# A change to a kernel

A Trainium2 kernel in raw Bass for eight cores. Each change is traced through the code before it is run; then its result is given, and at the end why.

## The inputs

From the reference program:

~~~python
D_MODEL = 1024
BATCH = 8
SEQ = 8192
DEPTH = 1
EPS = 1e-6
D_FF = 2816
A_WIDTH = 1024
A_GROUPS = 8
A_GROUP_DIM = A_WIDTH // A_GROUPS
A_CHUNK = 128
B_HEADS = 4
B_KEY_DIM = D_MODEL // 2
B_VAL_DIM = D_MODEL
B_HEAD_K = B_KEY_DIM // B_HEADS
B_HEAD_V = B_VAL_DIM // B_HEADS
B_GATE_RANK = 16
B_GATE_TAU = 16.0
B_CHUNK = 64
IN_SIZES = (A_WIDTH, A_WIDTH,
            B_KEY_DIM, B_KEY_DIM,
            B_VAL_DIM, B_VAL_DIM,
            B_GATE_RANK,
            2 * D_MODEL)
D_IN = sum(IN_SIZES)
kernel_name = "hybrid_gmlp_gla_macaron_block"
def setup_inputs(seed: int = 0) -> dict:
    key = jax.random.key(seed)
    ks = iter(jax.random.split(key, 32))
    L = DEPTH
    def w(shape, fan_in):
        return jax.random.normal(next(ks), shape, jnp.float32) * fan_in ** -0.5
    def gain(shape):
        return 1.0 + 0.1 * jax.random.normal(next(ks), shape, jnp.float32)
    def small(shape, scale):
        return scale * jax.random.normal(next(ks), shape, jnp.float32)
    return {
        "x": jax.random.normal(next(ks), (BATCH, SEQ, D_MODEL), jnp.float32),
        "ffn1_norm": gain((L, D_MODEL)),
        "ffn1_w_in": w((L, D_MODEL, 2 * D_FF), D_MODEL),
        "ffn1_w_out": w((L, D_FF, D_MODEL), D_FF),
        "mix_norm": gain((L, D_MODEL)),
        "w_in": w((L, D_MODEL, D_IN), D_MODEL),
        "b_gate": small((L, 2 * D_MODEL), 0.1),
        "a_ln_gain": gain((L, A_WIDTH)),
        "a_ln_bias": small((L, A_WIDTH), 0.02),
        "a_w_s": w((L, A_GROUPS, A_CHUNK, A_CHUNK), A_CHUNK),
        "a_b_s": gain((L, A_GROUPS, A_CHUNK)),
        "b_w_alpha": w((L, B_GATE_RANK, B_KEY_DIM), B_GATE_RANK),
        "b_b_alpha": small((L, B_KEY_DIM), 0.5),
        "b_head_norm": gain((L, B_HEADS, B_HEAD_V)),
        "w_proj_a": w((L, A_WIDTH, D_MODEL), A_WIDTH),
        "w_proj_b": w((L, B_VAL_DIM, D_MODEL), B_VAL_DIM),
        "w_o": w((L, D_MODEL, D_MODEL), D_MODEL),
        "ffn2_norm": gain((L, D_MODEL)),
        "ffn2_w_in": w((L, D_MODEL, 2 * D_FF), D_MODEL),
        "ffn2_w_out": w((L, D_FF, D_MODEL), D_FF),
        "final_norm": gain((D_MODEL,)),
    }
~~~

## The kernel

This version passes the check below. Parts that the changes do not touch are left out, as marked.

~~~python
import numpy as np
from contextlib import ExitStack
import concourse.bass as bass
import concourse.mybir as mybir
from concourse.bass_utils import run_bass_kernel_spmd
F32 = mybir.dt.float32
BF16 = mybir.dt.bfloat16
AF = mybir.ActivationFunctionType
ALU = mybir.AluOpType
AX = mybir.AxisListType
D = 1024
DFF = 2816
# ... lines 13 to 24 left out
SHARED = {
    "v_setup": ("zero", "negh", "smask_1", "wm", "ws_part", "nba", "tabA", "t_zero", "ident", "hgh"),
    "v_norm": ("sums_read", "rs_part", "rs_moved", "rs_sum", "rs_spread", "rstd"),
    "v_first": ("in_scaled", "in_gated", "row_a_scaled", "row_a_out"),
# ... lines 29 to 75 left out
def write_program(nc, es, S, n_pass):
# ... lines 77 to 130 left out
    CN = {"F1": 0, "MX": 8, "F2": 16, "FIN": 24}
# ... lines 132 to 136 left out
    dcol = small[:, 32:48]
# ... lines 138 to 204 left out
    def tensor_program(e):
        held = [None] * 8
        turn = [0]
        def bank(mm, key, freed):
            b = turn[0] % 8
            turn[0] += 1
# ... lines 211 to 260 left out
        def row_a(m, blk):
            u = ("F1A", "f1o", m)
            W = weights(u)
            b = bank("row_a", (blk, m), ("row_a_out", blk, m))
# ... lines 265 to 278 left out
        def decay_alr(blk, hi):
            b = bank("alr_mm", (blk,), ("alr4", blk))
            e.wait_ge(*S.at("norm_h", "MX", blk, 7))
# ... lines 282 to 346 left out
        def mixer(p, hi):
            uk, uq = (p, "mw", MW["k"]), (p, "mw", MW["q"])
            W = weights(uk)
            for h in range(4):
                b = bank("k_mm", (p, h), ("k_dec", p, h))
                for kc in range(8):
                    if h == 0:
                        e.wait_ge(*S.at("norm_h", "MX", p, kc))
# ... lines 355 to 362 left out
            tok_pair(p, hi, 0, ("vb0", "vb1"), "vb_mm", "vb")
# ... lines 364 to 367 left out
            tok_pair(p, hi, 1, ("vb0", "vb1"), "vb_mm", "vb")
# ... lines 369 to 372 left out
            tok_pair(p, hi, 2, ("vb0", "vb1"), "vb_mm", "vb")
            kv(p, 1)
            scores(p, 3)
            tok_pair(p, hi, 3, ("vb0", "vb1"), "vb_mm", "vb")
            kv(p, 2)
            tok_pair(p, hi, 0, ("va0", "va1"), "va_mm", "va")
            kv(p, 3)
            for s in range(1, 4):
                tok_pair(p, hi, s, ("va0", "va1"), "va_mm", "va")
# ... lines 382 to 424 left out
        def decay(blk, hi, i):
            if i == 0:
                decay_alr(blk, hi)
            elif blk == 1:
                decay_heads(blk, (i - 1,))
            elif i == 1:
# ... lines 431 to 471 left out
        for _ in range(8):
# ... lines 473 to 498 left out
        for p in range(n_pass):
# ... lines 500 to 503 left out
            elif p == 1:
# ... lines 505 to 508 left out
            elif p < LAST:
# ... lines 510 to 536 left out
    def scalar_program(e):
        table = [None]
        turn = [0]
# ... lines 540 to 543 left out
        taken = [None] * 4
        def temp(what, key, freed):
            i = turn[0] % 4
            turn[0] += 1
            if taken[i]:
                e.wait_ge(*S.at(*taken[i]))
            taken[i] = freed
# ... lines 551 to 566 left out
        def silu_a(blk, c):
            tables("silu")
            i = S.get("tp", blk, c)
            e.wait_ge(*S.at("in_scaled", blk, c))
            e.activation(out=ta[:, i, :], in_=ta[:, i, :], func=AF.Silu).then_inc(*S.up("in_silu", blk, c))
        def decay_head(blk, h):
            t = temp("dec", (blk, h), ("scan", blk, h))
# ... lines 574 to 579 left out
        def decay_exp(blk, h):
            tables("exp")
            e.wait_ge(*S.at("scan", blk, h))
# ... lines 583 to 585 left out
        def vb(p, s, half):
            e.wait_ge(*S.at("vb_mm", p, s, half))
            e.copy(out=vbm[:, 2 * s + half, :], in_=ps[S.get("bank", "vb_mm", p, s, half)][:]).then_inc(
# ... lines 589 to 598 left out
        def va(p, s, half):
            tables("gelu")
            e.wait_ge(*S.at("va_mm", p, s, half))
            e.activation(out=Gv(s, half), in_=ps[S.get("bank", "va_mm", p, s, half)][:], func=AF.Gelu).then_inc(
# ... lines 603 to 607 left out
        def head_scale(p):
# ... lines 609 to 612 left out
            elif p:
# ... lines 614 to 616 left out
            e.wait_ge(*S.at("ss_ln", p))
            e.activation(out=rs[:], in_=rs[:], func=AF.Exp, scale=-0.5).then_inc(*S.up("ss_rs", p))
            e.wait_ge(*S.at("ss_rs", p))
            if p < 2:
                return
            e.dma_start(out=rs_d, in_=rs[0:128:32, :]).then_inc(*S.dma("rs_out", p))
        def head_copy(p, h):
            for q in range(2):
                ins = e.copy(out=rh(h)[32 * q:32 * q + 32, :], in_=rs[32 * h:32 * h + 32, :])
            ins.then_inc(*S.up("rh_s", p, h))
        def head_spread(p):
            e.wait_ge(*S.at("rs_out", p))
            e.dma_start(out=EEf[:, 2048:4096], in_=rs_d.rearrange("h n -> (h n)").partition_broadcast(128)).then_inc(
                *S.dma("rh", p))
        def r_tanh(p, t):
            tile = temp("r", (p, t), ("og", p, t))
            tables("gelu", "silu")
            e.wait_ge(*S.at("r_mm", p, t))
            e.activation(out=tile, in_=ps[S.get("bank", "r_mm", p, t)][:], func=AF.Tanh, scale=0.5).then_inc(
                *S.up("r_tanh", p, t))
        def u_gelu(p, m):
            t = temp("u", (p, m), ("u", p, m))
            tables("gelu")
            e.wait_ge(*S.at("u_mm", p, m))
            e.activation(out=t, in_=ps[S.get("bank", "u_mm", p, m)][:], func=AF.Gelu).then_inc(*S.up("u_gelu", p, m))
        def g_tanh(p, m, br):
            t = temp("g", (p, m, br), ("merged", p, m))
            tables("gelu", "silu")
            e.wait_ge(*S.at("g_mm", p, m, br))
            e.activation(out=t, in_=ps[S.get("bank", "g_mm", p, m, br)][:], func=AF.Tanh,
                         bias=bgh[:, 8 * br + m:8 * br + m + 1], scale=0.5).then_inc(*S.up("g_tanh", p, m, br))
        def silu(f, blk, c):
            t = temp("f", (f, blk, c), ("gated", f, blk, c))
            tables("silu")
            e.wait_ge(*S.at("fa_mm", f, blk, c))
            e.activation(out=t, in_=ps[S.get("bank", "fa_mm", f, blk, c)][:], func=AF.Silu).then_inc(
                *S.up("silu", f, blk, c))
        def norm_squares(kind, blk):
            for c in range(8):
                if kind == "F1":
                    ready = (f"x{buf(blk)}{c // 2}", blk)
                elif kind == "MX":
                    ready = ("row_a_out", blk, c) if blk < 3 else ("x_ffn", "F1", blk, c)
                elif kind == "F2":
                    ready = ("x_mix", blk, c)
                else:
                    ready = ("x_ffn", "F2", blk, c)
                square(kind, blk, c, ready)
                yield
        for c in range(8):
            e.wait_ge(*S.at(f"xp0{c}"))
            if c > 3:
                e.wait_ge(*S.at("sum0", c - 4))
            e.activation(out=ta[:, c % 4, :].bitcast(BF16)[:, 0:512], in_=X[0][:, c, :], func=AF.Square).then_inc(
                *S.up("sq0", c))
        tables("exp")
        e.wait_ge(*S.at("sum0", 7))
        e.activation(out=rstd[:], in_=ps[S.get("bank", "sum0")][:], func=AF.Ln, bias=eps_c, scale=1.0 / D).then_inc(
            *S.up("ln0"))
        e.wait_ge(*S.at("ln0"))
        e.activation(out=rstd[:], in_=rstd[:], func=AF.Exp, scale=-0.5).then_inc(*S.up("rstd0"))
        for c in range(3):
            square("F1A", 1, c, (f"xp1{c}",))
        silu_a(0, 0)
        silu_a(0, 1)
        for c in range(3, 8):
            square("F1A", 1, c, (f"xp1{c}",))
        silu_a(1, 0)
        silu_a(1, 1)
        for c in range(3):
            square("F1A", 2, c, (f"x2{c // 2}", 2))
        silu_a(0, 2)
        silu_a(0, 3)
        for c in range(3, 8):
            square("F1A", 2, c, (f"x2{c // 2}", 2))
        for blk, j in [(1, 1), (0, 2), (2, 0), (2, 1), (1, 2), (2, 2)] + \
                [(blk, j) for j in range(3, 11) for blk in range(3)]:
            silu_a(blk, 2 * j)
# ... lines 695 to 701 stand in the diff
            decay_exp(0, h)
# ... lines 703 to 710 stand in the diff
                e.wait_ge(*S.at("t_zero"))
            e.wait_ge(*S.at("q_dec", p, 0))
            e.copy(out=Sbf(0), in_=Tst[:].rearrange("p h n -> p (h n)")).then_inc(*S.up("sbf", p, 0, 3))
            vb(p, 0, 0)
# ... lines 715 to 730 stand in the diff
                va(p, s, 1)
            for t in range(8):
                o_square(p, t)
                r_tanh(p, t)
            head_scale(p)
            if p >= 2:
                fill = norm_squares("F1", p + 1) if not last else norm_squares("F2", p - 1)
            for m in range(8):
                if early and m < 4:
                    head_copy(p, m)
                u_gelu(p, m)
                if not early and m == 0:
                    head_spread(p)
            for m in range(8):
                g_tanh(p, m, 0)
                g_tanh(p, m, 1)
                next(fill, None)
                next(fill, None)
                if p == 0 and m >= 5:
                    decay_head(1, m - 5)
                    decay_exp(1, m - 5)
            if p == 0:
                decay_head(1, 3)
                decay_exp(1, 3)
                continue
            if p == 1:
                silu("F2", 0, 0)
                for c in range(1, NF):
                    silu("F2", 0, c)
                    if c == 1:
                        fill = norm_squares("MX", 2)
                    next(fill, None)
                    next(fill, None)
                nxt = 2
            elif not last:
                fill = norm_squares("F2", p - 1)
                for c in range(NF):
                    silu("F1", p + 1, c)
                    if c > 0:
                        next(fill, None)
                        next(fill, None)
                for _ in norm_squares("MX", p + 1):
                    pass
                for c in range(NF):
                    silu("F2", p - 1, c)
                nxt = p + 1
            else:
                fill = norm_squares("F2", p)
                silu("F2", p - 1, 0)
                for c in range(1, NF):
                    silu("F2", p - 1, c)
                    next(fill, None)
                    next(fill, None)
                for _ in norm_squares("FIN", p - 1):
                    pass
                for c in range(NF):
                    silu("F2", p, c)
                break
            fill = norm_squares("FIN", p - 1)
            next(fill)
            for h in range(4):
                decay_head(nxt, h)
                decay_exp(nxt, h)
                next(fill)
            for _ in fill:
                pass
        x = X[buf(LAST)]
        for m in range(4):
            square("END", LAST, m, ("x_ffn", "F2", LAST, m))
        for half in range(2):
            tk = slice(half * 256, half * 256 + 256)
            for m in range(4, 8):
                t = temp("end", (half, m), ("end_add", half, m))
                e.wait_ge(*S.at("x_end", half, m))
                e.activation(out=t[:, 0:256], in_=x[:, m, tk], func=AF.Square).then_inc(*S.up("end_square", half, m))
            tables("exp")
            e.wait_ge(*S.at("end_sum", half))
            e.activation(out=rstd[:, tk], in_=ps[S.get("bank", "end_sum", half)][:, 0:256], func=AF.Ln, bias=eps_c,
                         scale=1.0 / D).then_inc(*S.up("end_ln", half))
            e.wait_ge(*S.at("end_ln", half))
            e.activation(out=rstd[:, tk], in_=rstd[:, tk], func=AF.Exp, scale=-0.5).then_inc(*S.up("end_rstd", half))
    def vector_program(e):
        fill = [iter(())]
        norms = [0]
        tp = [0]
        def step(n=1):
            for _ in range(n):
                next(fill[0], None)
        def flush():
            for _ in fill[0]:
                pass
        def sq_add(kind, blk, c):
            e.wait_ge(*S.at("square", kind, blk, c))
            if c > 1:
                e.wait_ge(*S.at("sq_add", kind, blk, c - 1))
            e.tensor_tensor(out=acc[:], in0=acc[:], in1=tq[:, c % 2, :], op=ALU.add).then_inc(
                *S.up("sq_add", kind, blk, c))
        def sums_to_pool(kind, blk, t):
            n = norms[0]
            norms[0] += 1
            R = rq[:, 0:64]
            e.wait_ge(*S.at("sq_add", kind, blk, 7))
            e.transpose(out=t, in_=acc[:]).then_inc(*S.up("sums_read", n))
            e.wait_ge(*S.at("sums_read", n))
            e.tensor_reduce(out=R[:, 0:16], in_=t.rearrange("p (t n) -> p t n", t=16), axis=AX.X,
                            op=ALU.add).then_inc(*S.up("rs_part", n))
            e.wait_ge(*S.at("rs_part", n))
            for q in range(1, 4):
                ins = e.tensor_copy(out=R[0:32, 16 * q:16 * q + 16], in_=R[32 * q:32 * q + 32, 0:16])
            ins.then_inc(*S.up("rs_moved", n))
            e.wait_ge(*S.at("rs_moved", n))
            e.tensor_reduce(out=rq[0:32, 64:80], in_=R[0:32, :].rearrange("p (q t) -> p t q", q=4), axis=AX.X,
                            op=ALU.add).then_inc(*S.up("rs_sum", kind, blk))
        def scale_from_pool(kind, blk, t):
            e.wait_ge(*S.at("rs_pow", kind, blk))
            for q in range(1, 4):
                ins = e.tensor_copy(out=rq[32 * q:32 * q + 32, 64:80], in_=rq[0:32, 64:80])
            ins.then_inc(*S.up("rs_spread", kind, blk))
            e.wait_ge(*S.at("rs_spread", kind, blk))
            e.transpose(out=t.rearrange("p (t n) -> p t n", t=16),
                        in_=rq[:, 64:80].unsqueeze(2).to_broadcast([128, 16, 32])).then_inc(*S.up("rstd", kind, blk))
        def norm(kind, blk, hi=None):
            x = X[buf(blk)]
            for c in range(1, 8):
                sq_add(kind, blk, c)
                yield
            sums_to_pool(kind, blk, rstd[:])
            yield
            yield
            yield
            scale_from_pool(kind, blk, rstd[:])
            yield
            e.wait_ge(*S.at("rstd", kind, blk))
            for c in range(8):
                dst = x[:, c, :] if hi is None else H[hi][:, c, :]
                e.scalar_tensor_tensor(out=dst, in0=x[:, c, :], scalar=cols[:, CN[kind] + c:CN[kind] + c + 1],
                                       in1=rstd[:], op0=ALU.mult, op1=ALU.mult).then_inc(*S.up("norm_h", kind, blk, c))
                if hi is not None or c % 2:
                    yield
        def raw_h(blk, c, arrived):
            e.wait_ge(*S.at(*arrived))
            e.tensor_scalar(out=Hx[blk][:, c, :], in0=X[blk][:, c, :], scalar1=cols[:, c:c + 1], scalar2=None,
                            op0=ALU.mult).then_inc(*S.up("raw_h", blk, c))
        def cast_piece(j, c):
            e.wait_ge(*S.at(f"wf{c}", j))
            e.tensor_copy(out=ring[:, j, 512 * c:512 * c + 512], in_=EEf[:, 512 * c:512 * c + 512]).then_inc(
                *S.up("w_cast", j, c))
        def in_scale(blk, c):
            i = tp[0] % 4
            tp[0] += 1
            S.put(("tp", blk, c), i)
            e.wait_ge(*S.at("in_a", blk, c))
            e.tensor_tensor(out=ta[:, i, :], in0=ps[S.get("bank", "in_a", blk, c)][:], in1=rs0[blk],
                            op=ALU.mult).then_inc(*S.up("in_scaled", blk, c))
        def in_gate(blk, c):
            e.wait_ge(*S.at("in_silu", blk, c))
            e.wait_ge(*S.at("in_b", blk, c))
# ... lines 888 to 894 stand in the diff
                            op=ALU.mult).then_inc(*S.up("row_a_scaled", blk, m))
            e.wait_ge(*S.at("row_a_scaled", blk, m))
            e.scalar_tensor_tensor(out=X[blk][:, m, :], in0=ta[:, i, :], scalar=0.5, in1=X[blk][:, m, :],
                                   op0=ALU.mult, op1=ALU.add).then_inc(*S.up("row_a_out", blk, m))
        def alr_copy(blk):
            e.wait_ge(*S.at("alr_mm", blk))
            e.tensor_copy(out=alr4, in_=ps[S.get("bank", "alr_mm", blk)][:]).then_inc(*S.up("alr4", blk))
            e.wait_ge(*S.at("alr4", blk))
            e.tensor_tensor(out=alr4[0:32, :], in0=alr4[0:32, :], in1=alr4[32:64, :], op=ALU.add)
            e.tensor_tensor(out=alr4[64:96, :], in0=alr4[64:96, :], in1=alr4[96:128, :], op=ALU.add).then_inc(
                *S.up("alr2", blk))
            e.wait_ge(*S.at("alr2", blk))
            e.tensor_tensor(out=alr[0:32, :], in0=alr4[0:32, :], in1=alr4[64:96, :], op=ALU.add).then_inc(
                *S.up("alr1", blk))
            e.wait_ge(*S.at("alr1", blk))
            for h in range(1, 4):
                ins = e.tensor_copy(out=alr[32 * h:32 * h + 32, :], in_=alr[0:32, :])
            ins.then_inc(*S.up("alr", blk))
        def scan(blk, h):
            e.wait_ge(*S.at("dec_ln", blk, h))
            e.tensor_tensor_scan(out=E2(h), data0=smask[:], data1=ta[:, S.get("ta", "dec", blk, h), :], initial=0.0,
                                 op0=ALU.mult, op1=ALU.add).then_inc(*S.up("scan", blk, h))
        def chunk_decay(blk, h):
            e.wait_ge(*S.at("e1", blk, h))
            e.tensor_copy(out=dcol[:, 4 * h:4 * h + 4],
                          in_=E1(h).rearrange("p (s n) -> p s n", s=4)[:, :, 127]).then_inc(*S.up("dcol", blk, h))
        def x_row(done, mm, mmkey, dst):
            e.wait_ge(*S.at(mm, *mmkey))
            e.scalar_tensor_tensor(out=dst, in0=ps[S.get("bank", mm, *mmkey)][:], scalar=0.5, in1=dst,
                                   op0=ALU.mult, op1=ALU.add).then_inc(*S.up(*done))
        def gated(f, blk, c):
            e.wait_ge(*S.at("silu", f, blk, c))
            e.wait_ge(*S.at("fb_mm", f, blk, c))
            e.tensor_tensor(out=Bt[:, c, :], in0=ps[S.get("bank", "fb_mm", f, blk, c)][:],
                            in1=ta[:, S.get("ta", "f", f, blk, c), :], op=ALU.mult).then_inc(
                                *S.up("gated", f, blk, c))
        def score_mask(p, s):
            e.wait_ge(*S.at("sc_mm", p, s))
            e.tensor_tensor(out=scm(s).rearrange("p (h n) -> p h n", h=4),
                            in0=ps[S.get("bank", "sc_mm", p, s)][:].rearrange("p (h n) -> p h n", h=4),
                            in1=mask1[:].unsqueeze(1).to_broadcast([128, 4, 128]), op=ALU.mult).then_inc(
                                *S.up("scm", p, s))
        def state(p, s):
            for h in range(4):
                if h % 2 == 0:
                    e.wait_ge(*S.at("kv_mm", p, s, h // 2))
                e.wait_ge(*S.at("sbf", p, s, h if s else 3))
                sc = 1.0 if s == 0 else dcol[:, 4 * h + s - 1:4 * h + s]
                o = (h % 2) * 256
                e.scalar_tensor_tensor(out=Tst[:, h, :], in0=Tst[:, h, :], scalar=sc,
                                       in1=ps[S.get("bank", "kv_mm", p, s, h // 2)][:, o:o + 256],
                                       op0=ALU.mult, op1=ALU.add).then_inc(*S.up("t_new", p, s, h))
        def ln_stats(p, s):
            for half in range(2):
                e.wait_ge(*S.at("va", p, s, half))
                ins = e.bn_stats(out=bn6(s)[:, 6 * half:6 * half + 6], in_=Gv(s, half))
            ins.then_inc(*S.up("bn", p, s))
            e.wait_ge(*S.at("bn", p, s))
            e.bn_aggr(out=mv(s), in_=bn6(s)).then_inc(*S.up("mv", p, s))
        def ln_apply(p, s):
            e.wait_ge(*S.at("ln_pow", p, s))
            e.tensor_scalar(out=uT[:, :, tok(s)], in0=G2(s).rearrange("p (g n) -> p g n", g=8),
                            scalar1=mv(s)[:, 0:1], scalar2=mv(s)[:, 1:2], op0=ALU.subtract,
                            op1=ALU.mult).then_inc(*S.up("ln", p, s))
        def r_gated(p, t):
            tile = ta[:, S.get("ta", "r", p, t), :]
            e.wait_ge(*S.at("r_tanh", p, t))
            e.scalar_tensor_tensor(out=tile, in0=tile, scalar=1.0, in1=ps[S.get("bank", "r_mm", p, t)][:], op0=ALU.add,
                                   op1=ALU.mult).then_inc(*S.up("r_gated", p, t))
            e.wait_ge(*S.at("r_gated", p, t))
            e.wait_ge(*S.at("o_sq", p, t))
            e.wait_ge(*S.at("ln", p, t // 2))
            e.tensor_tensor(out=Gt(t), in0=ps[S.get("bank", "o_mm", p, t)][:], in1=tile, op=ALU.mult).then_inc(
                *S.up("og", p, t))
        def head_copies(p):
            e.wait_ge(*S.at("ss_rs", p))
            for h in range(4):
                for q in range(2, 4):
# ... lines 973 to 1007 left out
        def mix_rows(p):
            for m in range(8):
                x_row(("x_mix", p, m), "wo_mm", (p, m), X[buf(p)][:, m, :])
                step()
# ... lines 1012 to 1048 left out
        scale_from_pool("F1A", 2, rs0[2])
        e.wait_ge(*S.at("rstd", "F1A", 2))
        for blk, j in [(0, 2), (2, 0), (2, 1), (1, 2), (2, 2)] + [(blk, j) for j in range(3, 11) for blk in range(3)]:
            for c in (2 * j, 2 * j + 1):
                in_scale(blk, c)
                in_gate(blk, c)
        def constants():
            e.memset(smask[:], 1.0).then_inc(*S.up("smask_1"))
            e.wait_ge(*S.at("smask_1"))
            e.memset(smask[:].rearrange("p (s n) -> p s n", s=4)[:, :, 0:1], 0.0)
            e.wait_ge(*S.at("c_walr"))
            e.tensor_copy(out=walr[:].rearrange("p k n -> p (k n)"), in_=walr_st)
            e.wait_ge(*S.at("c_wal"))
            e.tensor_copy(out=wal4[:], in_=wal_st)
            e.wait_ge(*S.at("c_umask"))
            e.tensor_copy(out=mask1[:], in_=u_st)
            e.tensor_copy(out=ident[:, 0:1], in_=u_st[:, 0:1])
            e.tensor_tensor(out=ident[:, 1:128], in0=u_st[:, 1:128], in1=u_st[:, 0:127], op=ALU.subtract).then_inc(
                *S.up("ident"))
            e.tensor_scalar(out=hgh, in0=cols[:, CN_HG:CN_HG + 8], scalar1=0.5, scalar2=None, op0=ALU.mult).then_inc(
                *S.up("hgh"))
            e.tensor_scalar(out=bgh, in0=cols[:, CN_BG:CN_BG + 16], scalar1=0.5, scalar2=None, op0=ALU.mult)
            e.tensor_scalar(out=nba, in0=cols[:, CN_BA:CN_BA + 4], scalar1=-1.0, scalar2=None, op0=ALU.mult).then_inc(
                *S.up("nba"))
            yield
            e.wait_ge(*S.at("c_wst"))
            e.tensor_tensor(out=wm.rearrange("p (g n) -> p g n", g=8), in0=wst.rearrange("p (g n) -> p g n", g=8),
                            in1=u_st.unsqueeze(1).to_broadcast([128, 8, 128]), op=ALU.mult).then_inc(*S.up("wm", 0))
            e.wait_ge(*S.at("wm", 0))
            e.tensor_copy(out=WsTm[:].rearrange("p g n -> p (g n)"), in_=wm)
            for part in range(3):
                if part:
                    e.wait_ge(*S.at("wm", part))
                e.tensor_copy(out=ws_parts[part], in_=wm).then_inc(*S.up("ws_part", part))
                if part < 2:
                    e.wait_ge(*S.at("ws_part", part))
                    e.tensor_tensor(out=wm, in0=wm, in1=ws_parts[part], op=ALU.subtract).then_inc(
                        *S.up("wm", part + 1))
                yield
            e.wait_ge(*S.at("ws_sum"))
            e.wait_ge(*S.at("c_bs"))
            for g in range(8):
                ins = e.scalar_tensor_tensor(
                    out=tabA[:, g, :], in0=ps[S.get("bank", "ws_sum", g // 4)][:, (g % 4) * 128:(g % 4) * 128 + 128],
                    scalar=cols[:, CN_LB + g:CN_LB + g + 1], in1=tabA[:, g, :], op0=ALU.mult, op1=ALU.add)
            ins.then_inc(*S.up("tabA"))
            yield
        made = constants()
        for m in range(5):
            for blk in range(3):
                row_a(m, blk)
            next(made, None)
            if m > 0:
                sq_add("MX", 0, m)
        for m in (5, 6, 7):
            row_a(m, 0)
            sq_add("MX", 0, m)
        def rest(kind, blk, hi):
            x = X[buf(blk)]
            sums_to_pool(kind, blk, rstd[:])
            yield
            scale_from_pool(kind, blk, rstd[:])
            e.wait_ge(*S.at("rstd", kind, blk))
            yield
            for c in range(8):
                e.scalar_tensor_tensor(out=H[hi][:, c, :], in0=x[:, c, :],
                                       scalar=cols[:, CN[kind] + c:CN[kind] + c + 1], in1=rstd[:], op0=ALU.mult,
                                       op1=ALU.mult).then_inc(*S.up("norm_h", kind, blk, c))
            yield
        fill[0] = rest("MX", 0, 0)
        step()
        row_a(5, 1)
        step()
        step()
        row_a(5, 2)
        row_a(6, 1)
        row_a(6, 2)
        for _ in made:
# ... lines 1127 to 1138 stand in the diff
            if p == 0:
                fill[0] = norm("MX", 1, 1)
            elif p == 1:
                fill[0] = norm("F2", 0, 1 - hp)
            for h in range(4):
                e.wait_ge(*S.at("k_mm", p, h))
# ... lines 1145 to 1157 stand in the diff
            state(p, 0)
            score_mask(p, 2)
            step(2)
            state(p, 1)
# ... lines 1162 to 1168 stand in the diff
            for s in range(1, 4):
                step(2)
                ln_stats(p, s)
                ln_apply(p, s)
            flush()
            for t in range(8):
                r_gated(p, t)
            for m in range(8):
                spatial(p, m)
                if early and m == 0:
                    head_copies(p)
                u_gated(p, m)
                if m > 2:
                    o_scaled(p, m - 3)
            for t in range(5, 8):
                o_scaled(p, t)
            if p >= 2:
                fill[0] = norm("F1", p + 1, 1 - hp) if not last else norm("F2", p - 1, 1 - hp)
            for m in range(8):
                branch(p, m, 0)
                step(2)
                branch(p, m, 1)
                merge(p, m)
                step(2 if m > 3 else 0)
                if p == 0 and m == 3:
                    alr_copy(1)
                if p == 0 and m >= 5:
                    scan(1, m - 5)
                    chunk_decay(1, m - 5)
            flush()
            if p == 0:
                scan(1, 3)
                chunk_decay(1, 3)
                mix_rows(0)
                hp = 1
                continue
            if p == 1:
                gated("F2", 0, 0)
                mix_rows(1)
                fill[0] = norm("MX", 2, hp)
                for c in range(1, NF):
                    gated("F2", 0, c)
                    step(2)
                flush()
                prev, nxt, hn = 0, 2, hp
            elif not last:
                gated("F1", p + 1, 0)
                mix_rows(p)
                fill[0] = norm("F2", p - 1, hp)
                for c in range(1, NF):
                    gated("F1", p + 1, c)
                    step(2)
                flush()
                fill[0] = norm("MX", p + 1, 1 - hp)
                for m in range(8):
                    x_row(("x_ffn", "F1", p + 1, m), "row_mm", ("F1", p + 1, m), X[buf(p + 1)][:, m, :])
                    if m > 0:
                        step()
                for c in range(NF):
                    gated("F2", p - 1, c)
                    step(2)
                flush()
                prev, nxt = p - 1, p + 1
                hp = 1 - hp
            else:
                gated("F2", p - 1, 0)
                mix_rows(p)
                fill[0] = norm("F2", p, hp)
                for c in range(1, NF):
                    gated("F2", p - 1, c)
                    step(2)
                flush()
                fill[0] = norm("FIN", p - 1)
                for m in range(8):
                    x_row(("x_ffn", "F2", p - 1, m), "row_mm", ("F2", p - 1, m), X[buf(p - 1)][:, m, :])
                    if m > 0:
                        step()
                for c in range(NF):
                    gated("F2", p, c)
                    step(2)
                flush()
                break
            fill[0] = norm("FIN", prev)
            for m in range(8):
# ... lines 1253 to 1255 left out
                if 2 <= m <= 5:
                    scan(nxt, m - 2)
                    chunk_decay(nxt, m - 2)
                    step()
# ... lines 1260 to 1270 left out
                if m > 4:
                    end_add(e, half, m - 1)
            end_add(e, half, 7)
        for half in range(2):
            tk = slice(half * 256, half * 256 + 256)
            e.wait_ge(*S.at("end_rstd", half))
            for c in range(8):
                e.scalar_tensor_tensor(out=x[:, c, tk], in0=x[:, c, tk], scalar=cols[:, 24 + c:25 + c],
                                       in1=rstd[:, tk], op0=ALU.mult, op1=ALU.mult).then_inc(*S.up("end_h", half, c))
    def end_add(e, half, m):
        tk = slice(half * 256, half * 256 + 256)
        t = ta[:, S.get("ta", "end", half, m), 0:256]
        e.wait_ge(*S.at("end_square", half, m))
        if half == 0 and m == 4:
            e.wait_ge(*S.at("sq_add", "END", LAST, 3))
        if m > 4:
            e.wait_ge(*S.at("end_add", half, m - 1))
        if m < 7:
            e.tensor_tensor(out=acc[:, tk], in0=acc[:, tk], in1=t, op=ALU.add).then_inc(*S.up("end_add", half, m))
        else:
            ins = e.tensor_tensor(out=tq[:, half, :].bitcast(BF16)[:, 0:256], in0=acc[:, tk], in1=t, op=ALU.add)
            ins.then_inc(*S.up("end_add", half, 7))
            S.same(("end_sq", half), ("end_add", half, 7))
    def gpsimd_program(e):
        convs = [("mw", j) for j in range(20)] + [("f2i", j) for j in range(11)] + [("f2o", j) for j in range(8)]
        made = [0]
        def convert(n, *after):
            for _ in range(n):
                if made[0] == len(convs):
                    return
                i = made[0]
                kind, j = convs[i]
                made[0] += 1
                e.wait_ge(*S.at(*after))
                if i >= 8:
                    e.wait_ge(*S.at("cv", *convs[i - 8]))
                w = w_src[kind].shape[-1]
                ins = e.dma_start(out=w_scr[kind][j][:, 0:w], in_=w_src[kind][j])
                ins.then_inc(*S.dma(f"cv{i % 8}", i))
                S.same(("cv", kind, j), (f"cv{i % 8}", i))
        def cast_load(i):
            u = units[i]
            n = w_src[u[1]].shape[-1]
            s = i % NRING
            if i >= NRING:
                e.wait_ge(*S.at("unit", *units[i - NRING]))
                e.wait_ge(*S.at("kept", *units[i - NRING]))
            e.dma_start(out=ring[:, s, 0:n], in_=w_src[u[1]][u[2]]).then_inc(*S.dma(f"wc{s}", i))
            S.same(("w_in",) + u, (f"wc{s}", i))
        def row_scale(kind, blk):
            r = rq[0:32, 64:80]
            e.wait_ge(*S.at("rs_sum", kind, blk))
            e.tensor_scalar(out=r, in0=r, scalar1=1.0 / D, scalar2=EPS, op0=ALU.mult, op1=ALU.add).then_inc(
                *S.up("rs_mean", kind, blk))
            e.wait_ge(*S.at("rs_mean", kind, blk))
            e.tensor_tensor(out=r, in0=r, in1=negh[0:32, :], op=ALU.pow).then_inc(*S.up("rs_pow", kind, blk))
        def inv_sqrt(ap, add, n, ready, done):
            e.wait_ge(*S.at(*ready))
            e.tensor_scalar(out=ap, in0=ap, scalar1=add, scalar2=None, op0=ALU.add).then_inc(*S.up("var_eps", *done))
            e.wait_ge(*S.at("var_eps", *done))
            e.tensor_tensor(out=ap, in0=ap, in1=negh[:, 0:n], op=ALU.pow).then_inc(*S.up(*done))
        e.wait_ge(*S.at("negh"))
        row_scale("F1A", 1)
        e.wait_ge(*S.at("in_b", 0, 3))
        cast_load(2)
        cast_load(3)
        row_scale("F1A", 2)
        for j in range(11):
            convert(1, "in_b", 2, 2 * j + 1)
            cast_load(j + 4)
        for m in range(5):
            if 15 + m < 19:
                e.wait_ge(*S.at("row_a", 2, m))
                cast_load(15 + m)
            convert(1, "row_a", 2, m)
        row_scale("MX", 0)
        convert(1, "row_a", 2, 5)
        convert(1, "row_a", 2, 6)
# ... lines 1349 to 1363 stand in the diff
                e.tensor_scalar(out=Tst[:, h, :], in0=Tst[:, h, :], scalar1=dcol[:, 4 * h + 3:4 * h + 4], scalar2=1.0,
                                op0=ALU.mult, op1=ALU.mult).then_inc(*S.up("t_scaled", p, h))
            for s in range(1, 4):
                inv_sqrt(mv(s)[:, 1:2], EPS, 1, ("mv", p, s), ("ln_pow", p, s))
            if early:
                convert(1, "r_mm", p, 1)
            if early:
                convert(1, "u_mm", p, 0)
                for m in (0, 3, 5):
                    convert(1, "pb_mm", p, m)
            if p == 1:
                convert(1, "fb_mm", "F2", 0, 1)
                convert(1, "fb_mm", "F2", 0, 4)
                row_scale("MX", 2)
                for c in (9, 13, 17, 20):
                    convert(1, "fb_mm", "F2", 0, c)
            elif p > 1 and not last:
                row_scale("F1", p + 1)
                row_scale("F2", p - 1)
                row_scale("MX", p + 1)
            elif last:
                row_scale("F2", p - 1)
                row_scale("F2", p)
                row_scale("FIN", p - 1)
    def sync_program(e):
        at_ = [0]
        def keep(i):
            u = units[i]
            n = w_src[u[1]].shape[-1]
            if i < 2:
                e.wait_ge(*S.at("w_cast", i, 7))
            else:
                e.wait_ge(*S.at("w_in", *u))
            e.dma_start(out=w_scr[u[1]][u[2]][:, 0:n], in_=ring[:, i % NRING, 0:n]).then_inc(
                *S.dma(f"ws{i % NRING}", i))
            S.same(("kept",) + u, (f"ws{i % NRING}", i))
        seen = set()
        def load_to(*upto):
            while at_[0] <= place[upto]:
                i = at_[0]
                at_[0] += 1
                u = units[i]
                n = w_src[u[1]].shape[-1]
                old = units[i - NRING]
                e.wait_ge(*S.at("unit", *old))
                if old[0] == "F1A":
                    e.wait_ge(*S.at("kept", *old))
                if u[1:] not in seen:
                    seen.add(u[1:])
                    if u[1] in ("f1i", "f1o"):
                        e.wait_ge(*S.at("kept", "F1A", u[1], u[2]))
                    else:
                        e.wait_ge(*S.at("cv", u[1], u[2]))
                e.dma_start(out=ring[:, i % NRING, 0:n], in_=w_scr[u[1]][u[2]][:, 0:n]).then_inc(
                    *S.dma(f"w{i % NRING}", i))
                S.same(("w_in",) + u, (f"w{i % NRING}", i))
        def load_x(blk):
            for q in range(4):
                if blk > 2:
                    e.wait_ge(*S.at(f"y{buf(blk)}{q}", blk - 3))
                e.dma_start(out=X[buf(blk)][:, 2 * q:2 * q + 2, :].rearrange("p c n -> p (c n)"),
                            in_=x_d[blk, q]).then_inc(*S.dma(f"x{buf(blk)}{q}", blk))
                S.same((f"x{buf(blk)}{q}", blk), (f"x{buf(blk)}{q}", blk))
        def store_y(blk):
            for q in range(4):
                e.wait_ge(*S.at("norm_h", "FIN", blk, 2 * q + 1))
                e.dma_start(out=y_d[blk, q], in_=X[buf(blk)][:, 2 * q:2 * q + 2, :].rearrange("p c n -> p (c n)")
                            ).then_inc(*S.dma(f"y{buf(blk)}{q}", blk))
        e.dma_start(out=cols[:], in_=cols_d).then_inc(*S.dma("c_cols"))
        for c in range(8):
            e.dma_start(out=X[0][:, c, :], in_=x_d[0, c // 2, :, (c % 2) * T:(c % 2) * T + T]).then_inc(
                *S.dma(f"xp0{c}"))
            e.dma_start(out=EEf[:, 512 * c:512 * c + 512], in_=wf_d[0, c]).then_inc(*S.dma(f"wf{c}", 0))
        for c in range(8):
            e.dma_start(out=X[1][:, c, :], in_=x_d[1, c // 2, :, (c % 2) * T:(c % 2) * T + T]).then_inc(
                *S.dma(f"xp1{c}"))
        load_x(2)
        e.dma_start(out=tabA[:].rearrange("p g n -> p (g n)"), in_=bs_d).then_inc(*S.dma("c_bs"))
# ... lines 1442 to 1489 left out
def build_nc(n_tok=SEQ):
    assert n_tok % T == 0 and n_tok // T >= 4
    known = None
    for _ in range(2):
# ... lines 1494 to 1506 left out
def make_in_maps(inputs, n_tok=SEQ, n_cores=8):
# ... lines 1508 to 1536 left out
    for name in MW_NAMES:
        if name in starts:
            mix.append(_tiles(win, starts[name] + ar(512)))
        elif name[0] == "g":
# ... lines 1541 to 1543 left out
        elif name[0] == "p":
# ... lines 1545 to 1583 left out
~~~

## The check

Each version is built for the chip and then run in the instruction-level simulator with its race detector on. The run must end, and the outputs must be finite and agree with the reference within bounds. A version can fail by a data race, a semaphore race, a deadlock, NaN or inf, wrong values, a read of memory that it has not written, or a refusal by the build. The simulator fills memory that was never written with NaN and refuses most reads of bytes that still belong to an earlier tile. The race detector takes semaphore waits and drains, with what follows from them, as order. Queue order serves between TensorE's matmuls and transposes, except in the row-tile case below; on another engine it does not order a compute instruction's write after an earlier compute instruction's read, whatever the distance. It also counts as data races, when nothing orders them, two engines on one PSUM bank and 32-partition quadrant, reads included; two matmuls from different row tiles of one tiling mode into one bank and quadrant; and two Pool instructions in which different Q7 cores both read or both write the same 16 partitions, the cores being counted from each operand's start partition. A wait on an engine's compute instruction covers its earlier compute instructions. Most reads of SBUF or PSUM bytes last written under another tensor's name are refused, padding included.

## Change 1, to the kernel above

~~~diff
--- before.py
+++ after.py
@@ -695,7 +695,8 @@
             silu_a(blk, 2 * j + 1)
         for c in range(8):
             square("MX", 0, c, ("row_a_out", 0, c))
-        taken[:] = [("row_a_out", 2, 7)] * 4
+        taken[:] = [("row_a_out", 2, 7)] * 2 + [("row_a_out", 2, 4)] * 2
+        turn[0] = 2
         for h in range(4):
             decay_head(0, h)
         for h in range(4):
@@ -703,8 +704,6 @@
         for p in range(n_pass):
             early, last = p < 2, p == LAST
             fill = norm_squares("MX", 1) if p == 0 else norm_squares("F2", 0) if p == 1 else iter(())
-            for _ in fill:
-                pass
             if p > 0:
                 e.wait_ge(*S.at("t_scaled", p - 1, 3))
             else:
@@ -715,16 +714,24 @@
             vb(p, 0, 1)
             k_copy(p, 0)
             k_copy(p, 1)
+            next(fill, None)
+            next(fill, None)
             vb(p, 1, 0)
             vb(p, 1, 1)
             k_copy(p, 2)
             k_copy(p, 3)
+            next(fill, None)
+            next(fill, None)
             state(p, 0)
             vb(p, 2, 0)
             vb(p, 2, 1)
+            next(fill, None)
+            next(fill, None)
             state(p, 1)
             vb(p, 3, 0)
             vb(p, 3, 1)
+            next(fill, None)
+            next(fill, None)
             state(p, 2)
             for s in range(4):
                 va(p, s, 0)
@@ -888,7 +895,7 @@
             e.tensor_tensor(out=hid[blk][c], in0=ps[S.get("bank", "in_b", blk, c)][:],
                             in1=ta[:, S.get("tp", blk, c), :], op=ALU.mult).then_inc(*S.up("in_gated", blk, c))
         def row_a(m, blk):
-            i = tp[0] % 4
+            i = tp[0] % (4 if m < 5 else 2)
             tp[0] += 1
             e.wait_ge(*S.at("row_a", blk, m))
             e.tensor_tensor(out=ta[:, i, :], in0=ps[S.get("bank", "row_a", blk, m)][:], in1=rs0[blk],
@@ -1127,12 +1134,12 @@
             pass
         alr_copy(0)
         row_a(7, 1)
+        scan(0, 0)
+        scan(0, 1)
         row_a(7, 2)
+        scan(0, 2)
+        scan(0, 3)
         e.memset(Tst[:].rearrange("p h n -> p (h n)"), 0.0).then_inc(*S.up("t_zero"))
-        for h in range(4):
-            scan(0, h)
-        for h in range(4):
-            chunk_decay(0, h)
         hp = 0
         for p in range(n_pass):
             early, last = p < 2, p == LAST
@@ -1145,13 +1152,18 @@
                 e.wait_ge(*S.at("e2", p, h))
                 e.tensor_tensor(out=kp(h), in0=ps[S.get("bank", "k_mm", p, h)][:], in1=E2(h), op=ALU.mult).then_inc(
                     *S.up("k_dec", p, h))
-                step()
+                if not early:
+                    step()
             for h in range(4):
+                if p == 0:
+                    chunk_decay(0, h)
                 e.wait_ge(*S.at("q_mm", p, h))
                 e.scalar_tensor_tensor(out=qo(h), in0=ps[S.get("bank", "q_mm", p, h)][:], scalar=QSCALE, in1=E1(h),
                                        op0=ALU.mult, op1=ALU.mult).then_inc(*S.up("q_dec", p, h))
-                step()
-            step(2)
+                if not early:
+                    step()
+            if not early:
+                step(2)
             score_mask(p, 0)
             score_mask(p, 1)
             step(2)
@@ -1162,7 +1174,7 @@
             score_mask(p, 3)
             step(2)
             state(p, 2)
-            step()
+            step(3 if early else 1)
             ln_stats(p, 0)
             state(p, 3)
             ln_apply(p, 0)
@@ -1349,15 +1361,15 @@
         convert(1, "dec_mm", 0, 3)
         for p in range(n_pass):
             early, last = p < 2, p == LAST
-            if p == 0:
-                row_scale("MX", 1)
-            elif p == 1:
-                row_scale("F2", 0)
+            if early:
+                convert(1, "vb_mm", p, 1, 1)
+                if p == 0:
+                    row_scale("MX", 1)
+                else:
+                    row_scale("F2", 0)
+                convert(1, "va_mm", p, 0, 1)
             else:
                 row_scale("FIN", p - 2)
-            if early:
-                convert(1, "vb_mm", p, 1, 1)
-                convert(1, "va_mm", p, 0, 1)
             inv_sqrt(mv(0)[:, 1:2], EPS, 1, ("mv", p, 0), ("ln_pow", p, 0))
             for h in range(4):
                 e.wait_ge(*S.at("t_new", p, 3, h))
~~~

### Trace

1. The diff, hunk by hunk.
 - Scalar, before `decay_head(0, h)`: `taken` becomes two entries `("row_a_out", 2, 7)` and two `("row_a_out", 2, 4)`; `turn[0] = 2`. Touches the four `ta` slots.
 - Scalar pass head: the loop that drains `fill` goes.
 - Scalar pass body: four pairs of `next(fill, None)` are put between `vb`, `k_copy` and `state`. Touches `tq` squares.
 - Vector `row_a`: slot is `tp[0] % (4 if m < 5 else 2)`.
 - Vector: the scans of block 0 go between `row_a(7, 1)`, `row_a(7, 2)` and `t_zero`; `chunk_decay(0, h)` moves into the q loop.
 - Vector: `step()` in the k and q loops only if not early; `step(2)` likewise; later `step(3 if early else 1)`.
 - Pool: `convert(1, "vb_mm", p, 1, 1)` goes before `row_scale`, and the FIN `row_scale` stays in the else.

2. Slots in `row_a`. `in_scale` runs 66 times in all (22 columns, 3 blocks), so `tp[0]` is 66 if nothing else counts; the first `in_scale` calls are on left-out lines, but `S.put(("tp", ...))` covers each. For m < 5, 15 calls take tp 66 to 80: slots 2,3,0,1,... The last, (4,2), is tp 80, slot 0. The four before it are 79→3, 78→2, 77→1. Then nine calls with m ≥ 5 use tp 81 to 89 modulo 2: 1,0,1,0,1,0,1,0,1. So slots 2 and 3 are last used by `row_a(4,0)` (slot 2) and `row_a(4,1)` (slot 3). Both come before `("row_a_out", 2, 4)` on the Vector engine, and a wait on an engine's compute instruction covers its earlier compute instructions. Thus `taken` [2] and [3] are right.

3. Do the narrower slots race on Vector itself? In `row_a` the first write of `ta[:, i, :]` follows, for the same slot two calls earlier, the read by `scalar_tensor_tensor`. Queue order on Vector does not order a write after an earlier read, whatever the distance. Call n waits `row_a_scaled` of call n, then issues its out instruction (read of slot i). Call n+1 waits `row_a_scaled` of n+1, whose completion covers the earlier out of call n, since a wait on an engine's compute instruction covers its earlier compute instructions. Call n+2 then writes slot i after Vector itself waited `row_a_scaled` (n+1). So distance 2 is ordered. The boundary: tp 80 slot 0, tp 81 slot 1 (last used at 77), tp 82 slot 0 (last used at 80, with 81 waited between). This closes.

4. Scalar `temp`: `turn[0] = 2`, so `dec` head 0 gets slot 2, head 1 slot 3, head 2 slot 0, head 3 slot 1. Heads 0 and 1 wait `row_a_out` (2,4); heads 2 and 3 wait `row_a_out` (2,7). After four, turn is 6, so next is slot 2. `S.put` of `ta` is on left-out lines, and `scan` reads it by `S.get("ta", "dec", blk, h)`.

5. Could this deadlock? Vector now runs `row_a(7,1)`, `scan(0,0)`, `scan(0,1)`, `row_a(7,2)`, `scan(0,2)`, `scan(0,3)`. Scans 0 and 1 wait `dec_ln` of heads 0 and 1, which wait slots 2 and 3 by `row_a_out` (2,4), already issued. On Scalar, heads 0 to 3 come in order: heads 0 and 1 finish before head 2 waits `row_a_out` (2,7). That is issued after `scan(0,1)`, which needs only heads 0 and 1. No cycle between these two engines. TensorE supplies `dec_mm` for heads 0 and 1: `decay` has `elif blk == 1` with one head, and `elif i == 1` on left-out lines. Does `dec_mm` (0,0) come before `row_a` (2,7) matmuls, or need a bank freed by `row_a_out` (7,2)? The bank for `row_a` is freed by `("row_a_out", blk, m)`, and `row_a` matmuls feed Vector regardless. In the old code `alr_copy(0)` stood before `row_a(7,1)`, so TensorE interleaves the alr matmul before the last rows.
 If TensorE issues `row_a` (2,7) before `dec_mm`, scans 0 and 1 still get theirs unless a `dec_mm` bank's earlier user is `row_a` (2,7). That needs seven allocations between; `dec_mm` for block 0 is four. The deciding lines (431 to 498) are left out. No cycle follows from printed lines.

6. `decay_exp(0, h)` waits `scan`, and writes E1 and E2 on left-out lines. `chunk_decay(0, h)` waits `e1` and reads `E1(h)` at column 127. It moves before `q_dec` h. On Vector the first reader of `dcol` is `state(p, 1)`; then Pool `t_scaled` reads it. `state` at s=1 reads `dcol[:, 4*h+0]` as pointer scalar: is the write waited on? The wait in `state` is on `sbf` (p,1,h), a Scalar copy that follows `t_new` (0,0,h), a Vector instruction issued after all `chunk_decay`; completion covers the earlier ones. Closed. Pool waits `t_new` (p,3,h), covered as well. `dcol` overwritten by `chunk_decay(1, ...)` is unchanged.

7. Does anything else wait `dcol`? E1 rewriting by `decay_exp` of block 1 may; its lines 583 to 585 are left out, but a wait by name resolves to the new count, since `build_nc` runs two rounds with `known`. Semaphore numbers move with issue order; `S.at` on the name remains.

8. `norm` stepping, early passes. The generator yields: 7 after `sq_add`, then `sums_to_pool` and three yields, `scale_from_pool` and one, then the rstd wait and 8 yields if `hi` is given. Early steps: none in k and q; `step(2)` after masks 0 and 1 gives `sq_add` 1, 2; after `state(p,0)`, `score_mask(p,2)`, `step(2)` gives 3, 4; after `state(p,1)`, mask 3, `step(2)` gives 5, 6; after `state(p,2)`, `step(3)` gives 7, then `sums_to_pool`, then an empty yield. Then `ln_stats(p,0)`, `state(p,3)`, `ln_apply(p,0)`, and `step(2)` for s=1: the second empty yield and `scale_from_pool`? After `sums_to_pool` there are three yields: resume 8 stops at the first, 9 the second, 10 the third, 11 runs `scale_from_pool`. So s=1's two steps are resume 10 and 11; `scale_from_pool` runs before `ln_stats(p,1)`.

9. Pool order in early passes: `convert` waiting `vb_mm` (p,1,1), `row_scale`, `convert` waiting `va_mm` (p,0,1), `inv_sqrt` on `mv` (p,0), `t_new` waits, then `inv_sqrt` for s = 1 to 3. Vector's `scale_from_pool` waits `rs_pow`, which needs `rs_sum` from resume 8. Pool's first convert needs `vb_mm` (p,1,1), a TensorE matmul that comes before `kv(p,1)`, and Vector `ln_apply(p,0)` waits `ln_pow` (p,0), after `row_scale`. `rs_sum` is issued before `ln_stats(p,0)`. `va_mm` (p,0,1) follows `kv(p,2)` on TensorE, whose bank frees by `t_new` (earlier states). The convert also waits DMA `cv` eight back, from Pool itself earlier. No cycle.

10. Squares on Scalar: `fill` gives two squares after each of four points, eight in all. Vector wants `square` 0 to 2 by the first `step(2)`; square's own wait on a `tq` slot (two slots, `c % 2`) is on left-out lines, presumably `sq_add` two back. Square 0 writes `acc` perhaps (since `sq_add` adds `tq` into `acc` from c = 1).
 Run: Scalar `vb` 0, `k_copy` 0 and 1, squares 0, 1; `vb` 1, `k_copy` 2, 3, squares 2, 3; `state(p,0)` copy; `vb` 2; squares 4, 5; `state(p,1)`; `vb` 3; squares 6, 7; `state(p,2)`.
 Slot waits: square 3 wants `sq_add` 1, square 4 `sq_add` 2 (both before Vector's `state(p,0)`). First `step(2)` needs squares 1, 2, issued ahead of Scalar `state(p,0)`. Square 3 waits `sq_add` 1: issued after masks 0 and 1. Those need `sc_mm` 0 and 1.

11. Is there a cycle through `sc_mm` (p,1)? It needs q and k only, plus a bank; if TensorE's order puts `tok_pair` s=1 first, the `vb` banks need Scalar `vb(p,1)`, which precedes squares 2, 3. `tok_pair(p, hi, 2)` needs banks of earlier users: `vb(p,2)` follows square 3, which needs mask 1, whose matmul lies at or before the lines 369 to 372 by the pattern `kv(p,1)`, `scores(p,3)` after `tok_pair` 2. Second `step(2)` needs squares 3, 4: after `state(p,0)` and mask 2. Vector `state(p,0)` needs `kv_mm` (p,0), which needs `k_copy`, `vb(p,0)`: issued. Square 4's slot wait is on `sq_add` 2. Square 5 waits `sq_add` 3, after mask 2; `sc_mm` (p,2) precedes `tok_pair` 2 or 3 by the same pattern. Third `step(2)` needs squares 5, 6; square 6 follows Scalar `state(p,1)`, which needs `t_new` (p,1) — issued before that step — and `vb(p,3)`. `vb_mm` 3 follows `scores(p,3)` on TensorE, whose bank needs old users. Square 7 waits `sq_add` 5, after mask 3. `step(3)` needs square 7, issued before Scalar `state(p,2)`. Vector `state(p,2)` needs `sbf` (p,2,h), which comes from Scalar `state(p,1)`: `state(p,s)` on Scalar writing `sbf` s+1, as `Sbf(0)` is written first and only s 0 to 2 are called. No cycle.

12. Early p=1: squares of `F2` 0 wait `x_mix` (0, c), from `mix_rows(0)` in pass 0: before. For MX 1 the rows are `row_a_out`. `rq` and `rstd`: the norm's `rstd` write by `transpose` in `sums_to_pool` overwrites rstd read by `rest("MX",0)` on Vector; later waits order. `acc` first write by square 0 over the `sums_read` transpose of the earlier norm: on left-out lines.
 H[1] writes at the eight final yields: resumes 12 to 19: s=2 gets 12, 13, s=3 14, 15, `flush` the rest. H[1] for p=0 was raw input? `Hx` is left out. For p=1, H[1-hp]=H[0] was read by pass 0's matmuls; lateness only helps.

13. TensorE consumers of `norm_h` MX 1 wait by name in `decay_alr` and `mixer`. With block 1 decay in pass 0 after `m == 3` of branch, `flush()` stands before. Later production could stall only if TensorE wants it before `va_mm` or `u`; the early consumers are on left-out lines.

14. Weighing. Riskiest new access is the reuse of `ta` slots 2 and 3 by `dec` heads while `row_a` goes on; `tp[0] % 2` for m ≥ 5 with `("row_a_out", 2, 4)` closes it. Residual risk is a wait cycle on unseen TensorE lines around `dec_mm` and the bank turn. The forecast is a pass.

Verdict before the run: it passes the check (chance of passing: 77 in 100).

### Result

The version passed the check.

## Why change 1 passed

A near version failed with a data race:

~~~text
RaceCondition: Single-core race (core 0)
WRITE(sb_EE) without proper synchronization with prior op READ(sb_EE) which is DVE instruction #325, but this WRITE is only synchronized with DVE instructions through #324.
Prior Instruction I-44534 : DVE TensorCopy out=[dt.float32@sb_small_set+32:[[176, 128], [1, 4]]] in=[dt.float32@sb_EE_set+127:[[4096, 128], [128, 4]]]  update:S[dcol]++1
Current Instruction I-36938 : ACT TensorCopy out=[dt.bfloat16@sb_EE_set:[[8192, 128], [1, 1024]]] in=[dt.float32@sb_Tst_set:[[1024, 128], [1, 1024]]]  update:S[sbf]++1
~~~

From that version to this one:

~~~diff
--- before.py
+++ after.py
@@ -1156,9 +1156,9 @@
                     step()
             for h in range(4):
+                if p == 0:
+                    chunk_decay(0, h)
                 e.wait_ge(*S.at("q_mm", p, h))
                 e.scalar_tensor_tensor(out=qo(h), in0=ps[S.get("bank", "q_mm", p, h)][:], scalar=QSCALE, in1=E1(h),
                                        op0=ALU.mult, op1=ALU.mult).then_inc(*S.up("q_dec", p, h))
-                if p == 0:
-                    chunk_decay(0, h)
                 if not early:
                     step()
@@ -1175,5 +1175,5 @@
             step(2)
             state(p, 2)
-            step()
+            step(3 if early else 1)
             ln_stats(p, 0)
             state(p, 3)
~~~

The place that the near run's message names is the float32 row of `E1(0)`. In pass 0 Scalar runs `e.copy(out=Sbf(0), in_=Tst[:]...)` after `e.wait_ge(*S.at("q_dec", p, 0))` and a wait on `t_zero`. `Sbf(0)` lies on the bytes of `E1(0)`: the message gives the write as 1024 bfloat16 elements from the start of `sb_EE`, which is 512 float32 elements, while `chunk_decay(0, 0)` reads float32 elements 127, 255, 383 and 511.

By the rule in the check, a wait on an engine's compute instruction covers its earlier compute instructions. Before the change `chunk_decay` ran for all heads ahead of the q loop, so the `q_dec` wait covered it. Here `chunk_decay(0, h)` stands in the q loop ahead of `q_dec` for the same `h`, so the wait on `q_dec` of head 0 still covers head 0's read. The `t_zero` wait cannot: that memset precedes the q loop.

In the near version `chunk_decay(0, h)` came after `q_dec`. The message bears this out: the Vector read is #325 and the Scalar write is synchronized only through #324, which by the near version's order is the `q_dec` of head 0.

The other line that differs, `step(3 if early else 1)`, has no part in this message, but by the printed order the pass needs it too. With `step()` only seven resumes of `norm` come before `ln_apply(p, 0)` in an early pass, so `sums_to_pool`, the eighth, would stand behind Vector's wait on `ln_pow` (p, 0). Pool raises that only after `row_scale` has waited for `rs_sum`, which `sums_to_pool` gives. That would be a deadlock; it follows from the code, and no message shown reports it.

The trace in hindsight. One count is false: step 2 says "The four before it" and names three calls, 79, 78 and 77; nothing rests on it. The forecast held, but no step tested the read that the near run shows to be fragile. Step 6 followed the readers of `dcol` on Vector and Pool and left the bytes of `E1` that `chunk_decay` reads; step 7 named only `decay_exp` as a later writer of `E1`, not the copy into `Sbf(0)`. Step 14 put the risk on `ta` slots 2 and 3; steps 2 to 4 close that soundly, and apart from that count their numbers recount. Steps 8 and 9 rightly placed `rs_sum` before `ln_stats(p,0)`, but did not say that this hangs on `step(3 if early else 1)`. Steps 5, 11, 12 and 13 rested on left-out TensorE, `square` and `H` lines; the pass settles their doubts about a wait cycle or an unordered write in the simulator. Chip: not run.

To carry over. When a read is moved past an instruction that another engine waits on before overwriting the same bytes, check that the read is still issued before that instruction, and look for overlaid names such as `Sbf(0)` on `E1(0)`.
